# A change to a kernel

A Trainium2 kernel in Tile. Each change is traced through the code before it is run; then its result is given, and at the end why.

## The inputs

From the reference program:

~~~python
D_MODEL = 1024
BATCH = 1
SEQ = 512
DEPTH = 1
CONV_WIDTH_A = D_MODEL // 2
CONV_K = 3
N_HEADS = 8
HEAD_DIM = 64
N_KV_GROUPS = 2
HEADS_PER_GROUP = N_HEADS // N_KV_GROUPS
ATTN_WIDTH = N_HEADS * HEAD_DIM
KV_WIDTH = N_KV_GROUPS * HEAD_DIM
CMP_BLOCK = 32
CMP_STRIDE = 16
SEL_BLOCK = 64
N_SEL = 16
WINDOW = 512
Q_BLOCK = 128
N_NSA_BRANCH = 3
ROPE_THETA = 10000.0
D_FF = 2816
N_MERGE = 2
EPS = 1e-6
NEG = -1e30
FORCE = 1e9
SPLIT_SIZES = [CONV_WIDTH_A, CONV_WIDTH_A, CONV_WIDTH_A, ATTN_WIDTH] + [KV_WIDTH] * 6 + [N_NSA_BRANCH * N_HEADS, N_MERGE * D_MODEL]
IN_COLS = sum(SPLIT_SIZES)
kernel_name = "hybrid_shortconv_nsa_convffn_block"
_drawn_inputs = setup_inputs
def setup_inputs(seed: int = 0) -> dict:
    key = jax.random.key(seed)
    ks = jax.random.split(key, 24)
    L = DEPTH
    nrm = lambda k, shape, scale: jax.random.normal(k, shape, jnp.float32) * scale
    x = jax.random.normal(ks[0], (BATCH, SEQ, D_MODEL), jnp.float32)
    positions = (jnp.arange(SEQ, dtype=jnp.int32)[None, :] + jax.random.randint(ks[1], (BATCH, 1), 0, 1024, dtype=jnp.int32)).astype(jnp.int32)
    return {
        'x': x,
        'positions': positions,
        'norm1_g': 1.0 + nrm(ks[2], (L, D_MODEL), 0.02),
        'w_in': nrm(ks[3], (L, D_MODEL, IN_COLS), D_MODEL ** -0.5),
        'conv_a_w': nrm(ks[4], (L, CONV_K, CONV_WIDTH_A), CONV_K ** -0.5),
        'w_a_out': nrm(ks[5], (L, CONV_WIDTH_A, D_MODEL), CONV_WIDTH_A ** -0.5),
        'q_norm_g': 1.0 + nrm(ks[6], (L, HEAD_DIM), 0.02),
        'k_norm_g': 1.0 + nrm(ks[7], (L, N_NSA_BRANCH, HEAD_DIM), 0.02),
        'cmp_k_pe': nrm(ks[8], (L, CMP_BLOCK, HEAD_DIM), 0.1),
        'cmp_k_w1': nrm(ks[9], (L, CMP_BLOCK * HEAD_DIM, HEAD_DIM), (CMP_BLOCK * HEAD_DIM) ** -0.5),
        'cmp_k_w2': nrm(ks[10], (L, HEAD_DIM, HEAD_DIM), HEAD_DIM ** -0.5),
        'cmp_v_pe': nrm(ks[11], (L, CMP_BLOCK, HEAD_DIM), 0.1),
        'cmp_v_w1': nrm(ks[12], (L, CMP_BLOCK * HEAD_DIM, HEAD_DIM), (CMP_BLOCK * HEAD_DIM) ** -0.5),
        'cmp_v_w2': nrm(ks[13], (L, HEAD_DIM, HEAD_DIM), HEAD_DIM ** -0.5),
        'w_b_out': nrm(ks[14], (L, ATTN_WIDTH, D_MODEL), ATTN_WIDTH ** -0.5),
        'w_o': nrm(ks[15], (L, D_MODEL, D_MODEL), D_MODEL ** -0.5),
        'norm2_g': 1.0 + nrm(ks[16], (L, D_MODEL), 0.02),
        'w_ffn_in': nrm(ks[17], (L, D_MODEL, 2 * D_FF), D_MODEL ** -0.5),
        'ffn_conv_w': nrm(ks[18], (L, CONV_K, D_FF), CONV_K ** -0.5),
        'ffn_conv_b': nrm(ks[19], (L, D_FF), 0.02),
        'w_ffn_out': nrm(ks[20], (L, D_FF, D_MODEL), D_FF ** -0.5),
    }
def setup_inputs(seed=0):
    import zlib
    import numpy as np
    out = dict(_drawn_inputs(seed))
    spreads = {}
    factors = {'norm1_g': 2.953,
     'q_norm_g': 24.8,
     'k_norm_g': 24.663,
     'cmp_k_pe': 8.0,
     'cmp_v_pe': 30.57,
     'norm2_g': 13.837,
     'ffn_conv_b': 20.033}
    for name, (base, spread) in spreads.items():
        noise = np.random.default_rng([zlib.crc32(name.encode()), seed]).standard_normal(out[name].shape)
        drawn = base * np.exp(spread * noise) if base else spread * noise
        out[name] = __import__('jax').numpy.asarray(drawn.astype(out[name].dtype))
    for name, factor in factors.items():
        out[name] = (out[name] * factor).astype(out[name].dtype)
    return out
~~~

## The kernel

This version passes the check below.

~~~python
import math
from contextlib import ExitStack
import numpy as np
import concourse.bass as bass
import concourse.tile as tile
from concourse import mybir
from concourse._compat import with_exitstack
from concourse.masks import make_identity
F32 = mybir.dt.float32
F32R = mybir.dt.float32r
I32 = mybir.dt.int32
AF = mybir.ActivationFunctionType
ALU = mybir.AluOpType
AX = mybir.AxisListType
P = 128
D = 1024
S = 512
KD = D // P
NT = S // P
H = 8
G = 2
HG = H // G
HD = 64
HALF = HD // 2
CW = 512
ATT = H * HD
FF = 2816
NF = FF // P
CMPB = 32
STRIDE = 16
NC = S // STRIDE
EPS = 1e-6
NEG = -1e30
TWO_PI = 2.0 * math.pi
MAGIC = 12582912.0
C_Q = 512
C_V = C_Q + 256
C_G = C_V + 256
TOKC = C_G + 24
NW4 = 8
NWR = 3
NE = 3
NWU = 9
QT_ORDER = (0, 3, 2, 1)
NPT = 2
NF_T = 12
INV_FREQ = (10000.0 ** (-np.arange(HALF) / HALF)).astype(np.float32)
CH = ((0, 350), (350, 700), (700, TOKC))
G1, G2, CAW, FCW, FCB = 0, 8, 16, 28, 94
NPAR = 116
INV, GAIN, PE_, W2 = 0, 32, 288, 320
NPAR2 = 448
def _pieces(x, bits, n):
    out = []
    for _ in range(n - 1):
        e = math.floor(math.log2(abs(x)))
        q = 2.0 ** (e - bits + 1)
        c = math.floor(x / q) * q
        out.append(c)
        x -= c
    return out + [x]
@with_exitstack
def tile_block(ctx: ExitStack, tc: tile.TileContext, xT, pos, par, par2, w_tok, w_a3, w_gate, w_ao, w_bo, w_o,
               w_ff, w_dn, c_w1, out):
    nc = tc.nc
    sb = ctx.enter_context(tc.tile_pool(name="sb", bufs=1, side="left"))
    ps = ctx.enter_context(tc.tile_pool(name="ps", bufs=1, space=bass.MemoryType.PSUM))
    in_ctx = ExitStack()
    pa = in_ctx.enter_context(tc.tile_pool(name="pa", bufs=1, side="left"))
    at_ctx = ExitStack()
    pb = at_ctx.enter_context(tc.tile_pool(name="pb", bufs=1, side="right"))
    pr_ctx = ExitStack()
    pp = pr_ctx.enter_context(tc.tile_pool(name="pp", bufs=1, side="right"))
    def const(shape, name, dt=F32, pool=sb):
        return pool.tile(shape, dt, name=name, tag=name)
    def w_tmp(name, shape):
        t = pp.tile([P, TOKC], F32, name=name, tag="w4", bufs=NW4)
        v = t[:, :math.prod(shape)]
        if len(shape) == 2:
            v = v.rearrange("p (a b) -> p a b", a=shape[0])
        elif len(shape) == 3:
            v = v.rearrange("p (a b c) -> p a b c", a=shape[0], b=shape[1])
        return v
    def bank(tag, name, bufs):
        return ps.tile([P, 512], F32, name=name, tag=tag, bufs=bufs)
    def d_bank(name):
        return bank("d", name, 2)
    def s_bank(name):
        return bank("s", name, 3)
    def t_bank(name):
        return bank("t", name, 2)
    def o_bank(name):
        return bank("o", name, 1)
    def load_w(src, n, name, parts=1, pool=False):
        raw = sb.tile([P, TOKC], F32, name=f"wr_{name}", tag="wr", bufs=NWR)
        hi = sb.tile([P, TOKC], F32R, name=f"wh_{name}", tag="wh", bufs=2)
        lo = sb.tile([P, TOKC], F32R, name=f"wl_{name}", tag="wl", bufs=2)
        step = -(-n // parts)
        for a in range(0, n, step):
            b = min(n, a + step)
            nc.sync.dma_start(raw[:, a:b], src[:, a:b])
            nc.scalar.activation(hi[:, a:b], raw[:, a:b], AF.Copy)
            e = nc.gpsimd if pool else nc.vector
            e.tensor_sub(lo[:, a:b], raw[:, a:b], hi[:, a:b].bitcast(F32))
        return hi, lo
    ones = const([P, P], "ones")
    nc.gpsimd.memset(ones, 1.0)
    warm = const([P, 1], "warm")
    nc.scalar.activation(warm, ones[:, 0:1], AF.Exp)
    wu = d_bank("wu")
    for i in range(NWU):
        nc.tensor.matmul(wu[:, 0:P], ones, ones, start=True, stop=True)
    par_sb = const([P, NPAR], "par")
    nc.scalar.dma_start(par_sb, par)
    xg_h = const([P, KD, S], "xg_h", F32R, pa)
    xg_l = const([P, KD, S], "xg_l", F32R, pa)
    sq_sum = w_tmp("sq_sum", (S,))
    def tok_banks(rnd):
        return ([s_bank(f"pj_s{rnd}{i}") for i in range(3)] + [t_bank(f"pj_t{rnd}{i}") for i in range(2)] +
                [o_bank(f"pj_o{rnd}")])
    def tok_round(rnd, on_k=None):
        banks = tok_banks(rnd)
        for k in range(KD):
            if on_k:
                on_k(k)
            wh, wl = load_w(w_tok[k], TOKC, f"t{rnd}{k}", parts=3 if (rnd == 0 and k == 0) else 1)
            for j in range(2):
                tt = 2 * rnd + j
                ts_ = slice(tt * P, (tt + 1) * P)
                for c, (a, b) in enumerate(CH):
                    acc = banks[3 * j + c][:, :b - a]
                    nc.tensor.matmul(acc, xg_h[:, k, ts_], wh[:, a:b], start=k == 0, stop=False)
                    nc.tensor.matmul(acc, xg_l[:, k, ts_], wh[:, a:b], start=False, stop=False)
                    nc.tensor.matmul(acc, xg_h[:, k, ts_], wl[:, a:b], start=False, stop=k == KD - 1)
        return banks
    def prep_x(k):
        xr = w_tmp(f"xr{k}", (S,))
        nc.sync.dma_start(xr, xT[:, k, :])
        g = par_sb[:, G1 + k:G1 + k + 1]
        for c in ((slice(0, S // 2), slice(S // 2, S)) if k == 0 else (slice(0, S),)):
            nc.scalar.activation(xg_h[:, k, c], xr[:, c], AF.Copy, scale=g)
            nc.vector.scalar_tensor_tensor(xg_l[:, k, c], xr[:, c], g, xg_h[:, k, c].bitcast(F32),
                                           op0=ALU.mult, op1=ALU.subtract)
        if k == 0:
            nc.gpsimd.tensor_mul(sq_sum, xr, xr)
        else:
            sq = w_tmp(f"sq{k}", (S,))
            nc.scalar.activation(sq, xr, AF.Square)
            nc.gpsimd.tensor_add(sq_sum, sq_sum, sq)
    w1s = []
    for kv in range(2):
        w1s.append(w_tmp(f"w1_{kv}", (16, HD)))
    def on_k(k):
        prep_x(k)
        if k == 4:
            rotary_tables()
    pos_i = const([P, NT], "pos_i", I32, pp)
    nc.gpsimd.dma_start(pos_i, pos)
    par2_sb = const([P, NPAR2], "par2", F32, pp)
    nc.gpsimd.dma_start(par2_sb, par2)
    inv_sb = par2_sb[:, INV:INV + HALF]
    g_sb = par2_sb[:, GAIN:GAIN + 4 * HD].rearrange("p (a d) -> p a d", a=4)
    pe_sb = par2_sb[:, PE_:PE_ + 32].rearrange("p (a c) -> p a c", a=2)
    w2_sb = par2_sb[0:HD, W2:W2 + 2 * HD].rearrange("p (a c) -> p a c", a=2)
    tcos = const([P, 3, NT, HD], "tcos", F32, pp)
    tsin = const([P, 3, NT, HD], "tsin", F32, pp)
    def rotary_tables():
        pos_f = const([P, NT], "pos_f", F32, pp)
        nc.vector.tensor_copy(pos_f, pos_i)
        nc.vector.tensor_scalar(g_sb[:, 0], g_sb[:, 0], HD ** -0.5, None, op0=ALU.mult)
        ang = const([P, NT, HALF], "ang", F32, pp)
        n_t = const([P, NT, HALF], "n_t", F32, pp)
        sn = tsin[:, 2, :, HALF:]
        nc.gpsimd.tensor_tensor(ang, pos_f[:, :, None].to_broadcast([P, NT, HALF]),
                                inv_sb[:, None, :].to_broadcast([P, NT, HALF]), op=ALU.mult)
        nc.vector.tensor_scalar(n_t, ang, 1.0 / TWO_PI, MAGIC, op0=ALU.mult, op1=ALU.add)
        nc.vector.tensor_scalar(n_t, n_t, -MAGIC, None, op0=ALU.add)
        for c in _pieces(TWO_PI, 9, 4):
            nc.vector.scalar_tensor_tensor(ang, n_t, -c, ang, op0=ALU.mult, op1=ALU.add)
        nc.vector.tensor_scalar(ang, ang, 3.1415925, -3.1415925, op0=ALU.min, op1=ALU.max)
        hpi = const([P, 1], "hpi", F32, pp)
        nc.gpsimd.memset(hpi, math.pi / 2)
        nc.vector.scalar_tensor_tensor(n_t, ang, -1.0, ang, op0=ALU.mult, op1=ALU.max)
        nc.scalar.activation(sn, ang, AF.Sin)
        nc.scalar.activation(n_t, n_t, AF.Sin, bias=hpi, scale=-1.0)
        cs = n_t
        ns = ang
        nc.vector.tensor_scalar(ns, sn, -1.0, None, op0=ALU.mult)
        for i, gi in enumerate((0, 2, 3)):
            glo = g_sb[:, gi, None, 0:HALF].to_broadcast([P, NT, HALF])
            ghi = g_sb[:, gi, None, HALF:].to_broadcast([P, NT, HALF])
            nc.gpsimd.tensor_tensor(tcos[:, i, :, 0:HALF], cs, glo, op=ALU.mult)
            nc.gpsimd.tensor_tensor(tcos[:, i, :, HALF:], cs, ghi, op=ALU.mult)
            nc.gpsimd.tensor_tensor(tsin[:, i, :, 0:HALF], ns, ghi, op=ALU.mult)
            nc.gpsimd.tensor_tensor(tsin[:, i, :, HALF:], sn, glo, op=ALU.mult)
    banks0 = tok_round(0, on_k)
    for kv in range(2):
        nc.sync.dma_start(w1s[kv], c_w1[:, kv])
    ident = const([P, P], "ident")
    make_identity(nc, ident)
    causal = const([P, P], "causal", F32, pb)
    nc.gpsimd.memset(causal, 0.0)
    nc.gpsimd.affine_select(out=causal, in_=causal, compare_op=ALU.is_ge, fill=NEG, base=0,
                            pattern=[[-1, P]], channel_multiplier=1)
    cm_add = const([P, NT, NC], "cm_add", F32, pb)
    nc.gpsimd.memset(cm_add, 0.0)
    cm_one = const([P, NT, NC], "cm_one", F32, pb)
    nc.gpsimd.memset(cm_one, 1.0)
    for m, f in ((cm_add, NEG), (cm_one, 0.0)):
        nc.gpsimd.affine_select(out=m, in_=m, compare_op=ALU.is_ge, fill=f, base=-(CMPB - 1),
                                pattern=[[P, NT], [-STRIDE, NC]], channel_multiplier=1)
    mhalf = const([P, 12], "mhalf")
    nc.gpsimd.memset(mhalf, -0.5)
    def rsqrt(dst, src, n):
        nc.gpsimd.tensor_tensor(dst, src, mhalf[:, :n], op=ALU.pow)
    def row_scales(total, name, bank_of):
        pr = bank_of(f"pr_{name}")
        for t in range(NT):
            nc.tensor.matmul(pr[:, 2 * t:2 * t + 2], total[:, t * P:(t + 1) * P], ones[:, 0:2], start=True, stop=True)
        ms = sb.tile([P, NT], F32, name=f"ms_{name}", tag="ms")
        nc.vector.tensor_scalar(ms, pr[:, 0:2 * NT].rearrange("p (t two) -> p t two", two=2)[:, :, 0], 1.0 / D, EPS,
                                op0=ALU.mult, op1=ALU.add)
        r = sb.tile([P, NT], F32, name=f"r_{name}", tag=f"r_{name}")
        rsqrt(r, ms, NT)
        for t in range(NT):
            dg = sb.tile([P, P], F32, name=f"dg_{name}{t}", tag="dg", bufs=2)
            nc.vector.tensor_scalar(dg, ident, r[:, t:t + 1], None, op0=ALU.mult)
            nc.tensor.matmul(pr[:, t * P:(t + 1) * P], ones, dg, start=True, stop=True)
        rb = sb.tile([P, S], F32, name=f"rb_{name}", tag="rb")
        nc.scalar.activation(rb, pr, AF.Copy)
        return r, rb
    r1, r1b = row_scales(sq_sum, "n1", d_bank)
    r1sq = const([P, S], "r1sq", F32, pb)
    nc.gpsimd.tensor_mul(r1sq, r1b, r1b)
    def dense(acc, units, first=True, last=True):
        n = len(units)
        for i, (wh, wl, xh, xl) in enumerate(units):
            nc.tensor.matmul(acc, wh, xh, start=first and i == 0, stop=False)
            nc.tensor.matmul(acc, wl, xh, start=False, stop=False)
            nc.tensor.matmul(acc, wh, xl, start=False, stop=last and i == n - 1)
    def w_units(w, xh, xl, nk, k0=0, koff=0):
        wh, wl = w
        return [(wh[:, (koff + k) * P:(koff + k + 1) * P], wl[:, (koff + k) * P:(koff + k + 1) * P],
                 xh[:, k0 + k, :], xl[:, k0 + k, :]) for k in range(nk)]
    kHH = const([P, 4, NC + S], "kHH", F32R, pb)
    kL = const([P, 2, NC + S], "kL", F32R, pb)
    vc_t = const([HD, G, P], "vc_t", F32R, pb)
    kc2s = {}
    def compress_in(kv):
        U = S // 2 + 8
        w = load_w(w_a3[kv], D, f"kc{kv}")
        acc = d_bank(f"pkc{kv}")
        dense(acc, w_units(w, xg_h, xg_l, KD))
        kc2 = w_tmp(f"kc2_{kv}", (3, U))
        nc.gpsimd.memset(kc2, 0.0)
        nc.gpsimd.tensor_copy(kc2[:, 2, 0:16], pe_sb[:, kv])
        for g in range(G):
            for j in range(2):
                nc.vector.tensor_tensor(
                    kc2[j * HD:(j + 1) * HD, g, 0:S // 2],
                    acc[g * HD:(g + 1) * HD, :].rearrange("p (u two) -> p u two", two=2)[:, :, j],
                    r1b[g * HD:(g + 1) * HD, :].rearrange("p (u two) -> p u two", two=2)[:, :, j], op=ALU.mult)
        kc2s[kv] = kc2
    def compress(kv):
        kc2 = kc2s[kv]
        w1_sb = w1s[kv]
        ph = d_bank(f"ph{kv}")
        for kk in range(16):
            nc.tensor.matmul(ph[0:HD, 0:3 * NC], w1_sb[:, kk, :], kc2[:, :, kk:kk + 8 * (NC - 1) + 1:8],
                             start=kk == 0, stop=kk == 15)
        hb = pp.tile([HD, 3, 2 * NC], F32, name=f"hb{kv}", tag="hb")
        z, e, hid = (hb[:, i, :] for i in range(3))
        peb = pp.tile([HD, 1], F32, name=f"peb{kv}", tag="peb")
        nc.vector.tensor_copy(peb, ph[0:HD, 2 * NC:2 * NC + 1])
        nc.vector.tensor_scalar(z, ph[0:HD, 0:2 * NC], peb, None, op0=ALU.add)
        nc.scalar.activation(e, z, AF.Tanh, scale=0.5)
        nc.vector.tensor_scalar(e, e, 0.5, 0.5, op0=ALU.mult, op1=ALU.add)
        nc.vector.tensor_mul(hid, z, e)
        pc = d_bank(f"pc{kv}")
        if kv == 0:
            nc.tensor.matmul(pc[0:2 * NC, 0:HD], hid, w2_sb[:, kv, :], start=True, stop=True)
            kc = pp.tile([2 * NC, HD], F32, name="kcmp", tag="kcmp")
            nc.vector.tensor_copy(kc, pc[0:2 * NC, 0:HD])
            s_ = pp.tile([2 * NC, HD], F32, name="kcmp2", tag="kcmp2")
            ss = pp.tile([2 * NC, 2], F32, name="kss", tag="kss")
            nc.gpsimd.tensor_mul(s_, kc, kc)
            nc.vector.reduce_sum(ss[:, 0:1], s_, axis=AX.X)
            nc.vector.tensor_scalar(ss[:, 0:1], ss[:, 0:1], 1.0 / HD, EPS, op0=ALU.mult, op1=ALU.add)
            nc.gpsimd.tensor_tensor(ss[:, 1:2], ss[:, 0:1], mhalf[0:2 * NC, 0:1], op=ALU.pow)
            nc.vector.scalar_tensor_tensor(kc, kc, ss[:, 1:2], g_sb[0:2 * NC, 1, :], op0=ALU.mult, op1=ALU.mult)
            st = pp.tile([2 * NC, 2 * HD], F32R, name="kst", tag="kst")
            nc.vector.tensor_copy(st[:, 0:HD], kc)
            nc.vector.tensor_sub(st[:, HD:], kc, st[:, 0:HD].bitcast(F32))
            pt = d_bank("pkt")
            nc.tensor.transpose(pt[:, 0:2 * NC], st.bitcast(F32), ident[0:2 * NC, 0:2 * NC])
            for g in range(G):
                gs = slice(g * NC, (g + 1) * NC)
                nc.vector.tensor_copy(kHH[0:HD, g, 0:NC], pt[0:HD, gs])
                nc.vector.tensor_copy(kHH[HD:, g, 0:NC], pt[0:HD, gs])
                nc.vector.tensor_copy(kL[g * HD:(g + 1) * HD, 0, 0:NC], pt[HD:, gs])
        else:
            hd2 = pp.tile([HD, G, 2 * NC], F32, name="hd2", tag="hd2")
            for i in range(2):
                nc.vector.tensor_copy(hd2[:, :, i * NC:(i + 1) * NC], hid.rearrange("p (g n) -> p g n", g=G))
            for g in range(G):
                nc.tensor.matmul(pc[0:2 * NC, g * HD:(g + 1) * HD], hd2[:, g], w2_sb[:, kv, :], start=True, stop=True)
            for g in range(G):
                src = pc[0:2 * NC, g * HD:(g + 1) * HD]
                nc.vector.tensor_copy(vc_t[:, g, 0:HD], src)
                nc.vector.tensor_sub(vc_t[:, g, HD:], src, vc_t[:, g, 0:HD].bitcast(F32))
    v_t = const([P, NT, 4, P], "v_t", F32R, pb)
    gate_n = const([P, NT, 3 * H], "gate_n", F32, pb)
    qT = {}
    def evac(tt, banks):
        a = w_tmp(f"qkv{tt}", (TOKC,))
        for c, (lo, hi) in enumerate(CH):
            nc.scalar.activation(a[:, lo:hi], banks[c][:, :hi - lo], AF.Copy, scale=r1[:, tt:tt + 1])
        return a
    def qkv(tt, a, tp):
        qk = a[:, 0:C_V].rearrange("p (h d) -> p h d", d=HD)
        vv = a[:, C_V:C_G].rearrange("p (h d) -> p h d", d=HD)
        nc.scalar.activation(v_t[:, tt, :, 0:HD], vv, AF.Copy)
        nc.vector.tensor_sub(v_t[:, tt, :, HD:], vv, v_t[:, tt, :, 0:HD].bitcast(F32))
        gt = gate_n[:, tt, :]
        nc.scalar.activation(gt, a[:, C_G:TOKC], AF.Tanh, scale=0.5)
        nc.vector.tensor_scalar(gt, gt, 0.5, 0.5, op0=ALU.mult, op1=ALU.add)
        t2 = w_tmp(f"t2_{tt}", (12, HD))
        nc.scalar.activation(t2, qk, AF.Square)
        st = pp.tile([P, 2, 12], F32, name=f"qst{tt}", tag="qst", bufs=2)
        nc.vector.reduce_sum(st[:, 0], t2, axis=AX.X)
        nc.vector.tensor_scalar(st[:, 0], st[:, 0], 1.0 / HD, EPS, op0=ALU.mult, op1=ALU.add)
        rsqrt(st[:, 1], st[:, 0], 12)
        t1 = w_tmp(f"t1_{tt}", (12, HD))
        t2 = w_tmp(f"t2b_{tt}", (12, HD))
        k4 = lambda t: t[:, 8:12].rearrange("p (b g) d -> p b g d", b=2)
        bq = lambda tab, lo, hi: tab[:, 0, tt, None, lo:hi].to_broadcast([P, 8, hi - lo])
        bk = lambda tab, lo, hi: tab[:, 1:3, tt, None, lo:hi].to_broadcast([P, 2, 2, hi - lo])
        nc.vector.tensor_tensor(t1[:, 0:8], qk[:, 0:8], bq(tcos, 0, HD), op=ALU.mult)
        nc.vector.tensor_tensor(k4(t1), k4(qk), bk(tcos, 0, HD), op=ALU.mult)
        for o, i in ((0, HALF), (HALF, 0)):
            nc.gpsimd.tensor_tensor(t2[:, 0:8, o:o + HALF], qk[:, 0:8, i:i + HALF], bq(tsin, o, o + HALF),
                                    op=ALU.mult)
            nc.gpsimd.tensor_tensor(k4(t2)[:, :, :, o:o + HALF], k4(qk)[:, :, :, i:i + HALF],
                                    bk(tsin, o, o + HALF), op=ALU.mult)
        nc.vector.tensor_add(t1, t1, t2)
        nc.vector.tensor_tensor(t1, t1, st[:, 1, :, None].to_broadcast([P, 12, HD]), op=ALU.mult)
        spq = w_tmp(f"spq{tt}", (8, P))
        spk = w_tmp(f"spk{tt}", (4, P))
        both = lambda t: t.rearrange("p (b g) d -> p b g d", g=G)
        for g in range(G):
            hi, lo = slice(g * HD, (g + 1) * HD), slice((1 - g) * HD, (2 - g) * HD)
            for sp, src in ((spq[:, 4 * g:4 * g + 4], t1[:, 4 * g:4 * g + 4]),
                            (both(spk)[:, :, g], both(t1[:, 8:12])[:, :, g])):
                nc.scalar.activation(sp[:, :, hi].bitcast(F32R), src, AF.Copy)
                nc.vector.tensor_sub(sp[:, :, lo].bitcast(F32R), src, sp[:, :, hi])
        q = pb.tile([P, H, P], F32R, name=f"qT{tt}", tag="qT", bufs=NT)
        qT[tt] = q
        for b in range(3):
            pt = tp(f"pqt{tt}{b}")
            pv = pt.rearrange("p (h t) -> p h t", h=4)
            for i in range(4):
                src = spq[:, 4 * b + i, :] if b < 2 else spk[:, i, :]
                nc.tensor.transpose(pv[:, i, :], src, ident)
            if b < 2:
                nc.scalar.activation(q[:, 4 * b:4 * b + 4, :], pv, AF.Copy)
            else:
                ks = slice(NC + tt * P, NC + (tt + 1) * P)
                k2 = both(pv)
                for g in range(G):
                    hi, lo = slice(g * HD, (g + 1) * HD), slice((1 - g) * HD, (2 - g) * HD)
                    nc.vector.tensor_copy(both(kHH)[0:HD, :, g, ks], k2[hi, :, g])
                    nc.scalar.activation(both(kHH)[HD:, :, g, ks], k2[hi, :, g], AF.Copy)
                    nc.vector.tensor_copy(kL[hi, :, ks], k2[lo, :, g])
    yb_h = const([P, 4, S], "yb_h", F32R, pa)
    yb_l = const([P, 4, S], "yb_l", F32R, pa)
    def attend(pt_, g, qt):
        nk = (qt + 1) * P
        off = NC if qt < NT - 1 else 0
        q = qT[qt]
        hs = slice(g * HD, (g + 1) * HD)
        gates = gate_n[:, qt, g * HG * 3:(g + 1) * HG * 3].rearrange("p (h b) -> p h b", b=3)
        tag = f"{g}{qt}"
        def small(name, n, dt=F32):
            return pt_.tile([P, HG, n], dt, name=f"{name}{tag}", tag=name, bufs=2)
        def scores(w, i, br, a, b):
            h = g * HG + i
            nc.tensor.matmul(w, q[:, h, :], kHH[:, 2 * br + g, a:b], start=True, stop=False)
            nc.tensor.matmul(w, q[hs, h, :], kL[hs, br, a:b], start=False, stop=True)
        def scale_of(sums, br):
            nc.vector.reciprocal(sums, sums)
            nc.vector.tensor_mul(sums, sums, gates[:, :, br:br + 1])
        xc = small("xc", NC)
        if off == 0:
            pcm = t_bank(f"pcm{tag}").rearrange("p (h c) -> p h c", c=P)
            for i in range(HG):
                scores(pcm[:, i, 0:NC], i, 0, 0, NC)
            nc.vector.tensor_tensor(xc, pcm[:, :, 0:NC], cm_add[:, qt, None, :].to_broadcast([P, HG, NC]), op=ALU.add)
        acc = o_bank(f"po{tag}")
        for br in range(2):
            o = off if br == 0 else 0
            e = pt_.tile([P, HG, S], F32, name=f"e{tag}{br}", tag="e", bufs=NE)
            mx = small(f"mx{br}", 1)
            sums = small(f"sums{br}", 1)
            for i in range(HG):
                sc = s_bank(f"sc{tag}{i}{br}")
                scores(sc[:, 0:o + nk], i, br, NC - o, NC + nk)
                if o:
                    nc.vector.tensor_add(xc[:, i, :], sc[:, 0:NC], cm_add[:, qt, :])
                dg = sc[:, o + nk - P:o + nk]
                nc.vector.tensor_add(dg, dg, causal)
                nc.vector.tensor_reduce(mx[:, i], sc[:, o:o + nk], axis=AX.X, op=ALU.max, negate=True)
                nc.scalar.activation(e[:, i, 0:nk], sc[:, o:o + nk], AF.Exp, bias=mx[:, i], accum_out=sums[:, i])
            scale_of(sums, 1 + br)
            for i in range(HG):
                v = e[:, i, 0:nk]
                nc.scalar.activation(v, v, AF.Copy, scale=sums[:, i])
            if br == 0:
                mc = small("mc", 1)
                sc_ = small("sumc", 1)
                nc.vector.tensor_reduce(mc[:, :, 0], xc, axis=AX.X, op=ALU.max)
                nc.vector.tensor_tensor(xc, xc, mc.to_broadcast([P, HG, NC]), op=ALU.subtract)
                nc.scalar.activation(xc, xc, AF.Exp)
                nc.vector.reduce_sum(sc_[:, :, 0], xc, axis=AX.X)
                scale_of(sc_, 0)
                nc.gpsimd.tensor_tensor(xc, xc, cm_one[:, qt, None, :].to_broadcast([P, HG, NC]), op=ALU.mult)
                nc.gpsimd.tensor_tensor(xc, xc, sc_.to_broadcast([P, HG, NC]), op=ALU.mult)
                xs = small("xs", 2 * NC, F32R)
                nc.scalar.activation(xs[:, :, 0:NC], xc, AF.Copy)
                nc.vector.tensor_sub(xs[:, :, NC:], xc, xs[:, :, 0:NC].bitcast(F32))
                pt = t_bank(f"ptc{tag}")
                for i in range(HG):
                    nc.tensor.transpose(pt[0:2 * NC, i * P:(i + 1) * P], xs[:, i, :].bitcast(F32), ident)
                pc = pt_.tile([2 * NC, 512], F32R, name=f"pc{tag}", tag="pc", bufs=1)
                nc.scalar.activation(pc, pt[0:2 * NC, :], AF.Copy)
                nc.tensor.matmul(acc, vc_t[:, g, :], pc, start=True, stop=False)
            for kt in range(qt + 1):
                pt = t_bank(f"pt{tag}{kt}{br}")
                for i in range(HG):
                    nc.tensor.transpose(pt[:, i * P:(i + 1) * P], e[:, i, kt * P:(kt + 1) * P], ident)
                ph = pt_.tile([P, 512], F32R, name=f"ph{tag}{kt}{br}", tag="pth", bufs=NPT)
                pl = pt_.tile([P, 512], F32R, name=f"pl{tag}{kt}{br}", tag="ptl", bufs=NPT)
                nc.scalar.activation(ph, pt, AF.Copy)
                nc.vector.tensor_sub(pl, pt, ph.bitcast(F32))
                w = v_t[:, kt, 2 * br + g, :]
                nc.tensor.matmul(acc, w, ph, start=False, stop=False)
                nc.tensor.matmul(acc, w, pl, start=False, stop=kt == qt and br == 1)
        tmp = pt_.tile([HD, 512], F32, name=f"yt{tag}", tag="yt", bufs=1)
        nc.scalar.activation(tmp, acc[HD:, :], AF.Copy)
        yo = pt_.tile([P, 2, P], F32, name=f"yo{tag}", tag="yo", bufs=1)
        av = acc[0:HD, :].rearrange("p (a b t) -> p a b t", a=2, b=2)
        tv = tmp.rearrange("p (a b t) -> p a b t", a=2, b=2)
        for b in range(2):
            nc.vector.tensor_add(yo[b * HD:(b + 1) * HD], av[:, :, b], tv[:, :, b])
        dst = (slice(None), slice(2 * g, 2 * g + 2), slice(qt * P, (qt + 1) * P))
        nc.scalar.activation(yb_h[dst], yo, AF.Copy)
        nc.gpsimd.tensor_sub(yb_l[dst], yo, yb_h[dst].bitcast(F32))
    ya_h = const([P, 4, S], "ya_h", F32R, pa)
    ya_l = const([P, 4, S], "ya_l", F32R, pa)
    def causal_conv(dst, u, w, bias=None):
        if bias is None:
            nc.vector.tensor_scalar(dst, u[:, 0:S], w[:, 0:1], None, op0=ALU.mult)
        else:
            nc.vector.tensor_scalar(dst, u[:, 0:S], w[:, 0:1], bias, op0=ALU.mult, op1=ALU.add)
        nc.vector.scalar_tensor_tensor(dst, u[:, 1:S + 1], w[:, 1:2], dst, op0=ALU.mult, op1=ALU.add)
        nc.vector.scalar_tensor_tensor(dst, u[:, 2:S + 2], w[:, 2:3], dst, op0=ALU.mult, op1=ALU.add)
    def f_tile(name):
        return pa.tile([P, S + 2], F32, name=name, tag="f", bufs=NF_T)
    def conv_tile(i):
        accs = []
        for j in (1, 2, 0):
            w = load_w(w_a3[2 + 3 * i + j], D, f"a{i}{j}", pool=True)
            acc = d_bank(f"pa{i}{j}")
            dense(acc, w_units(w, xg_h, xg_l, KD))
            if j == 1:
                cs_ = f_tile(f"cs{i}")[:, 0:S]
                nc.vector.tensor_mul(cs_, acc, r1sq)
            elif j == 2:
                u = f_tile(f"u{i}")
                nc.gpsimd.memset(u[:, 0:2], 0.0)
                nc.vector.tensor_mul(u[:, 2:], acc, cs_)
                t = f_tile(f"ct{i}")[:, 0:S]
                causal_conv(t, u, par_sb[:, CAW + 3 * i:CAW + 3 * i + 3])
                nc.gpsimd.tensor_mul(t, t, r1b)
            else:
                nc.vector.tensor_mul(t, acc, t)
                nc.scalar.activation(ya_h[:, i, :], t, AF.Copy)
                nc.vector.tensor_sub(ya_l[:, i, :], t, ya_h[:, i, :].bitcast(F32))
    def gate_tile(j, t):
        w = load_w(w_gate[j], D, f"g{j}", pool=True)
        acc = d_bank(f"pg{j}")
        dense(acc, w_units(w, xg_h, xg_l, KD))
        nc.vector.tensor_mul(t, acc, r1b)
        nc.scalar.activation(t, t, AF.Tanh, scale=0.5)
    mix_a = {}
    def mix_a_pair(i):
        for j in (2 * i, 2 * i + 1):
            mix_a[j] = f_tile(f"ma{j}")[:, 0:S]
            gate_tile(j, mix_a[j])
        w = load_w(w_ao[i], D, f"ao{i}", pool=True)
        for n, j in enumerate((2 * i, 2 * i + 1)):
            acc = d_bank(f"pma{j}")
            dense(acc, w_units(w, ya_h, ya_l, 4, koff=4 * n))
            nc.vector.scalar_tensor_tensor(mix_a[j], mix_a[j], 1.0, acc, op0=ALU.add, op1=ALU.mult)
    a0 = evac(0, banks0[0:3])
    a1 = evac(1, banks0[3:6])
    compress_in(0)
    compress_in(1)
    compress(0)
    compress(1)
    qkv(0, a0, d_bank)
    qkv(1, a1, d_bank)
    banks1 = tok_round(1)
    a2 = evac(2, banks1[0:3])
    a3 = evac(3, banks1[3:6])
    qkv(2, a2, t_bank)
    qkv(3, a3, t_bank)
    pr_ctx.close()
    pt_ = at_ctx.enter_context(tc.tile_pool(name="pt", bufs=1, side="right"))
    for qt in QT_ORDER:
        for g in range(G):
            attend(pt_, g, qt)
    for i in range(4):
        conv_tile(i)
    for i in range(4):
        mix_a_pair(i)
    tb = {}
    for j in range(NF_T - 9):
        tb[j] = f_tile(f"tb{j}")[:, 0:S]
        gate_tile(KD + j, tb[j])
    at_ctx.close()
    px = ctx.enter_context(tc.tile_pool(name="px", bufs=1, side="right"))
    x1 = const([P, KD, S], "x1", F32, px)
    x1g_h = const([P, KD, S], "x1g_h", F32R, px)
    x1g_l = const([P, KD, S], "x1g_l", F32R, px)
    sq2 = const([P, S], "sq2", F32, px)
    mx_ctx = ExitStack()
    pc = mx_ctx.enter_context(tc.tile_pool(name="pc", bufs=1, side="right"))
    mix_h = const([P, KD, S], "mix_h", F32R, pc)
    mix_l = const([P, KD, S], "mix_l", F32R, pc)
    for i in range(4):
        for j in (2 * i, 2 * i + 1):
            if j not in tb:
                tb[j] = pc.tile([P, S], F32, name=f"tb{j}", tag="tb", bufs=2)
                gate_tile(KD + j, tb[j])
        w = load_w(w_bo[i], D, f"bo{i}")
        for n, j in enumerate((2 * i, 2 * i + 1)):
            acc = t_bank(f"pmb{j}")
            dense(acc, w_units(w, yb_h, yb_l, 4, koff=4 * n))
            m = tb[j]
            nc.vector.scalar_tensor_tensor(m, m, 1.0, acc, op0=ALU.add, op1=ALU.mult)
            nc.gpsimd.tensor_add(m, m, mix_a[j])
            nc.scalar.activation(mix_h[:, j, :], m, AF.Copy, scale=0.5)
            nc.vector.scalar_tensor_tensor(mix_l[:, j, :], m, 0.5, mix_h[:, j, :].bitcast(F32),
                                           op0=ALU.mult, op1=ALU.subtract)
    in_ctx.close()
    nc.sync.dma_start(x1, xT)
    for j in range(KD):
        w = load_w(w_o[j], D, f"o{j}")
        acc = d_bank(f"po_{j}")
        dense(acc, w_units(w, mix_h, mix_l, KD))
        g = par_sb[:, G2 + j:G2 + j + 1]
        xj = x1[:, j, :]
        nc.vector.tensor_add(xj, xj, acc)
        nc.scalar.activation(x1g_h[:, j, :], xj, AF.Copy, scale=g)
        nc.vector.scalar_tensor_tensor(x1g_l[:, j, :], xj, g, x1g_h[:, j, :].bitcast(F32),
                                       op0=ALU.mult, op1=ALU.subtract)
        if j == 0:
            nc.gpsimd.tensor_mul(sq2, xj, xj)
        else:
            sq = pc.tile([P, S], F32, name=f"sqb{j}", tag="tb", bufs=2)
            nc.gpsimd.tensor_mul(sq, xj, xj)
            nc.gpsimd.tensor_add(sq2, sq2, sq)
    mx_ctx.close()
    _, r2b = row_scales(sq2, "n2", t_bank)
    pf = ctx.enter_context(tc.tile_pool(name="pf", bufs=1, side="left"))
    a_h = const([P, NF, S], "a_h", F32R, pf)
    a_l = const([P, NF, S], "a_l", F32R, pf)
    c_bufs = []
    for i in range(2):
        u = const([P, S + 2], f"c{i}", F32, pf)
        nc.gpsimd.memset(u[:, 0:2], 0.0)
        c_bufs.append(u)
    for f in range(NF):
        u = c_bufs[f % 2]
        w = load_w(w_ff[f, 0], D, f"fg{f}")
        acc = s_bank(f"pfg{f}")
        dense(acc, w_units(w, x1g_h, x1g_l, KD))
        nc.vector.tensor_mul(u[:, 2:], acc, r2b)
        cv = pf.tile([P, S], F32, name=f"cv{f}", tag="cv", bufs=2)
        causal_conv(cv, u, par_sb[:, FCW + 3 * f:FCW + 3 * f + 3], par_sb[:, FCB + f:FCB + f + 1])
        nc.scalar.activation(cv, cv, AF.Silu)
        w = load_w(w_ff[f, 1], D, f"fu{f}")
        acc = d_bank(f"pfu{f}")
        dense(acc, w_units(w, x1g_h, x1g_l, KD))
        up = pf.tile([P, S], F32, name=f"up{f}", tag="up", bufs=2)
        nc.vector.tensor_mul(up, acc, r2b)
        nc.gpsimd.tensor_mul(up, up, cv)
        nc.scalar.activation(a_h[:, f, :], up, AF.Copy)
        nc.vector.tensor_sub(a_l[:, f, :], up, a_h[:, f, :].bitcast(F32))
    for j in range(KD):
        acc = d_bank(f"pdn{j}")
        for k0 in range(0, NF, KD):
            n = min(KD, NF - k0)
            w = load_w(w_dn[j, :, k0 * P:(k0 + n) * P], n * P, f"dn{j}{k0}")
            dense(acc, w_units(w, a_h, a_l, n, k0=k0), first=k0 == 0, last=k0 + n == NF)
        y = pf.tile([P, S], F32, name=f"y{j}", tag="y", bufs=2)
        nc.vector.tensor_add(y, acc, x1[:, j, :])
        nc.sync.dma_start(out[j], y)
def _tiles(w):
    k, n = w.shape
    return w.reshape(k // P, P, n // P, P).transpose(2, 1, 0, 3).reshape(n // P, P, k)
def _layout(x, positions, norm1_g, w_in, conv_a_w, w_a_out, q_norm_g, k_norm_g, cmp_k_pe, cmp_k_w1, cmp_k_w2,
            cmp_v_pe, cmp_v_w1, cmp_v_w2, w_b_out, w_o, norm2_g, w_ffn_in, ffn_conv_w, ffn_conv_b, w_ffn_out):
    w = w_in[0]
    cols = lambda a, n: w[:, a:a + n]
    q0 = 3 * CW
    kc, vc, ksl, vsl, kwn, vwn = (cols(q0 + ATT + i * P, P) for i in range(6))
    g0 = q0 + ATT + 6 * P
    tok = np.concatenate([cols(q0, ATT), ksl, kwn, vsl, vwn, cols(g0, 3 * H)], axis=1)
    a_b, a_c, a_x = (_tiles(cols(i * CW, CW)) for i in range(3))
    conv = np.stack([a_b, a_c, a_x], axis=1).reshape(-1, P, D)
    chan = lambda v: v.reshape(-1, P).T
    taps = lambda v: v.reshape(3, -1, P).transpose(2, 1, 0).reshape(P, -1)
    par = [chan(norm1_g[0]), chan(norm2_g[0]), taps(conv_a_w[0]), taps(ffn_conv_w[0]), chan(ffn_conv_b[0])]
    pair = lambda v: v.reshape(16, 2 * HD, -1).transpose(1, 0, 2)
    two = lambda t: t.reshape(-1, 2, P, t.shape[2]).transpose(0, 2, 1, 3).reshape(-1, P, 2 * t.shape[2])
    rows = lambda v: np.broadcast_to(v.reshape(1, -1), (P, v.size))
    w2 = np.concatenate([cmp_k_w2[0], cmp_v_w2[0]], axis=1)
    par2 = [rows(INV_FREQ), rows(q_norm_g), rows(k_norm_g[0]), pair(cmp_k_pe[0])[:, :, 0], pair(cmp_v_pe[0])[:, :, 0],
            np.concatenate([w2, np.zeros_like(w2)], axis=0)]
    ff = w_ffn_in[0]
    return dict(
        xT=x[0].T.reshape(KD, P, S).transpose(1, 0, 2),
        pos=positions[0].reshape(NT, P).T,
        par=np.concatenate(par, axis=1),
        par2=np.concatenate(par2, axis=1),
        w_tok=tok.reshape(KD, P, TOKC),
        w_a3=np.concatenate([_tiles(kc), _tiles(vc), conv], axis=0),
        w_gate=_tiles(cols(g0 + 3 * H, 2 * D)),
        w_ao=two(_tiles(w_a_out[0])),
        w_bo=two(_tiles(w_b_out[0])),
        w_o=_tiles(w_o[0]),
        w_ff=np.stack([_tiles(ff[:, :FF]), _tiles(ff[:, FF:])], axis=1),
        w_dn=_tiles(w_ffn_out[0]),
        c_w1=np.stack([pair(cmp_k_w1[0]), pair(cmp_v_w1[0])], axis=1),
    )
def kernel(**inputs):
    import concourse.bacc as bacc
    from concourse.bass_utils import run_bass_kernel_spmd
    nc = bacc.Bacc("TRN2", target_bir_lowering=False, num_devices=1)
    arrays, args = {}, {}
    for name, a in _layout(**{n: np.asarray(v) for n, v in inputs.items()}).items():
        a = np.ascontiguousarray(a)
        arrays[f"in_{name}_dram"] = a
        args[name] = nc.dram_tensor(f"in_{name}_dram", a.shape, mybir.dt.from_np(a.dtype), kind="ExternalInput").ap()
    args["out"] = nc.dram_tensor("out_0_dram", (KD, P, S), F32, kind="ExternalOutput").ap()
    with tile.TileContext(nc, schedule_with_timeline_sim=True) as tc:
        tile_block(tc, **args)
    r = run_bass_kernel_spmd(nc, [arrays], core_ids=[0])
    y = r.results[0]["out_0_dram"]
    return y.reshape(D, S).T.reshape(1, S, D)
~~~

## The check

Each version is built for the chip and then run in the instruction-level simulator with its race detector on. The run must end, and the outputs must be finite and agree with the reference within bounds. A version can fail by a data race, a semaphore race, a deadlock, NaN or inf, wrong values, a read of memory that it has not written, or a refusal by the build. The simulator fills memory that was never written with NaN and refuses most reads of bytes that still belong to an earlier tile. Tile gives a tile its slot at its first write; tiles of one tag take their slots in the order in which the code first writes them, while other ready work may be reordered; a deadlock over slots is found when the kernel is built. The race detector takes semaphore waits and drains, with what follows from them, as order. Queue order serves between TensorE's matmuls and transposes, except in the row-tile case below; on another engine it does not order a compute instruction's write after an earlier compute instruction's read, whatever the distance. It also counts as data races, when nothing orders them, two engines on one PSUM bank and 32-partition quadrant, reads included; two matmuls from different row tiles of one tiling mode into one bank and quadrant; and two Pool instructions in which different Q7 cores both read or both write the same 16 partitions, the cores being counted from each operand's start partition. A wait on an engine's compute instruction covers its earlier compute instructions. Most reads of SBUF or PSUM bytes last written under another tensor's name are refused, padding included.

## Change 1, to the kernel above

~~~diff
--- before.py
+++ after.py
@@ -183,6 +183,7 @@
         nc.vector.scalar_tensor_tensor(n_t, ang, -1.0, ang, op0=ALU.mult, op1=ALU.max)
         nc.scalar.activation(sn, ang, AF.Sin)
         nc.scalar.activation(n_t, n_t, AF.Sin, bias=hpi, scale=-1.0)
+        nc.scalar.activation(warm, ones[:, 0:1], AF.Tanh)
         cs = n_t
         ns = ang
         nc.vector.tensor_scalar(ns, sn, -1.0, None, op0=ALU.mult)
@@ -213,7 +214,7 @@
     nc.gpsimd.memset(mhalf, -0.5)
     def rsqrt(dst, src, n):
         nc.gpsimd.tensor_tensor(dst, src, mhalf[:, :n], op=ALU.pow)
-    def row_scales(total, name, bank_of):
+    def row_scales(total, name, bank_of, dg):
         pr = bank_of(f"pr_{name}")
         for t in range(NT):
             nc.tensor.matmul(pr[:, 2 * t:2 * t + 2], total[:, t * P:(t + 1) * P], ones[:, 0:2], start=True, stop=True)
@@ -222,14 +223,14 @@
                                 op0=ALU.mult, op1=ALU.add)
         r = sb.tile([P, NT], F32, name=f"r_{name}", tag=f"r_{name}")
         rsqrt(r, ms, NT)
+        nc.vector.tensor_tensor(dg, ident[:, None, :].to_broadcast([P, NT, P]), r[:, :, None].to_broadcast([P, NT, P]),
+                                op=ALU.mult)
         for t in range(NT):
-            dg = sb.tile([P, P], F32, name=f"dg_{name}{t}", tag="dg", bufs=2)
-            nc.vector.tensor_scalar(dg, ident, r[:, t:t + 1], None, op0=ALU.mult)
-            nc.tensor.matmul(pr[:, t * P:(t + 1) * P], ones, dg, start=True, stop=True)
+            nc.tensor.matmul(pr[:, t * P:(t + 1) * P], ones, dg[:, t, :], start=True, stop=True)
         rb = sb.tile([P, S], F32, name=f"rb_{name}", tag="rb")
         nc.scalar.activation(rb, pr, AF.Copy)
         return r, rb
-    r1, r1b = row_scales(sq_sum, "n1", d_bank)
+    r1, r1b = row_scales(sq_sum, "n1", d_bank, w_tmp("dg_n1", (NT, P)))
     r1sq = const([P, S], "r1sq", F32, pb)
     nc.gpsimd.tensor_mul(r1sq, r1b, r1b)
     def dense(acc, units, first=True, last=True):
@@ -244,7 +245,7 @@
                  xh[:, k0 + k, :], xl[:, k0 + k, :]) for k in range(nk)]
     kHH = const([P, 4, NC + S], "kHH", F32R, pb)
     kL = const([P, 2, NC + S], "kL", F32R, pb)
-    vc_t = const([HD, G, P], "vc_t", F32R, pb)
+    vc_t = const([P, G, P], "vc_t", F32R, pb)
     kc2s = {}
     def compress_in(kv):
         U = S // 2 + 8
@@ -261,53 +262,51 @@
                     acc[g * HD:(g + 1) * HD, :].rearrange("p (u two) -> p u two", two=2)[:, :, j],
                     r1b[g * HD:(g + 1) * HD, :].rearrange("p (u two) -> p u two", two=2)[:, :, j], op=ALU.mult)
         kc2s[kv] = kc2
-    def compress(kv):
-        kc2 = kc2s[kv]
-        w1_sb = w1s[kv]
-        ph = d_bank(f"ph{kv}")
-        for kk in range(16):
-            nc.tensor.matmul(ph[0:HD, 0:3 * NC], w1_sb[:, kk, :], kc2[:, :, kk:kk + 8 * (NC - 1) + 1:8],
-                             start=kk == 0, stop=kk == 15)
-        hb = pp.tile([HD, 3, 2 * NC], F32, name=f"hb{kv}", tag="hb")
-        z, e, hid = (hb[:, i, :] for i in range(3))
-        peb = pp.tile([HD, 1], F32, name=f"peb{kv}", tag="peb")
-        nc.vector.tensor_copy(peb, ph[0:HD, 2 * NC:2 * NC + 1])
-        nc.vector.tensor_scalar(z, ph[0:HD, 0:2 * NC], peb, None, op0=ALU.add)
+    def compress():
+        ph = d_bank("ph")
+        hb = pp.tile([HD, 3, 2, 2 * NC], F32, name="hb", tag="hb")
+        z, e, hid = (hb[:, i] for i in range(3))
+        peb = pp.tile([HD, 2], F32, name="peb", tag="peb")
+        for kv in range(2):
+            h = ph[0:HD, kv * P:(kv + 1) * P]
+            for kk in range(16):
+                nc.tensor.matmul(h[:, 0:3 * NC], w1s[kv][:, kk, :], kc2s[kv][:, :, kk:kk + 8 * (NC - 1) + 1:8],
+                                 start=kk == 0, stop=kk == 15)
+            nc.vector.tensor_copy(peb[:, kv:kv + 1], h[:, 2 * NC:2 * NC + 1])
+            nc.vector.tensor_scalar(z[:, kv], h[:, 0:2 * NC], peb[:, kv:kv + 1], None, op0=ALU.add)
         nc.scalar.activation(e, z, AF.Tanh, scale=0.5)
         nc.vector.tensor_scalar(e, e, 0.5, 0.5, op0=ALU.mult, op1=ALU.add)
         nc.vector.tensor_mul(hid, z, e)
-        pc = d_bank(f"pc{kv}")
-        if kv == 0:
-            nc.tensor.matmul(pc[0:2 * NC, 0:HD], hid, w2_sb[:, kv, :], start=True, stop=True)
-            kc = pp.tile([2 * NC, HD], F32, name="kcmp", tag="kcmp")
-            nc.vector.tensor_copy(kc, pc[0:2 * NC, 0:HD])
-            s_ = pp.tile([2 * NC, HD], F32, name="kcmp2", tag="kcmp2")
-            ss = pp.tile([2 * NC, 2], F32, name="kss", tag="kss")
-            nc.gpsimd.tensor_mul(s_, kc, kc)
-            nc.vector.reduce_sum(ss[:, 0:1], s_, axis=AX.X)
-            nc.vector.tensor_scalar(ss[:, 0:1], ss[:, 0:1], 1.0 / HD, EPS, op0=ALU.mult, op1=ALU.add)
-            nc.gpsimd.tensor_tensor(ss[:, 1:2], ss[:, 0:1], mhalf[0:2 * NC, 0:1], op=ALU.pow)
-            nc.vector.scalar_tensor_tensor(kc, kc, ss[:, 1:2], g_sb[0:2 * NC, 1, :], op0=ALU.mult, op1=ALU.mult)
-            st = pp.tile([2 * NC, 2 * HD], F32R, name="kst", tag="kst")
-            nc.vector.tensor_copy(st[:, 0:HD], kc)
-            nc.vector.tensor_sub(st[:, HD:], kc, st[:, 0:HD].bitcast(F32))
-            pt = d_bank("pkt")
-            nc.tensor.transpose(pt[:, 0:2 * NC], st.bitcast(F32), ident[0:2 * NC, 0:2 * NC])
-            for g in range(G):
-                gs = slice(g * NC, (g + 1) * NC)
-                nc.vector.tensor_copy(kHH[0:HD, g, 0:NC], pt[0:HD, gs])
-                nc.vector.tensor_copy(kHH[HD:, g, 0:NC], pt[0:HD, gs])
-                nc.vector.tensor_copy(kL[g * HD:(g + 1) * HD, 0, 0:NC], pt[HD:, gs])
-        else:
-            hd2 = pp.tile([HD, G, 2 * NC], F32, name="hd2", tag="hd2")
-            for i in range(2):
-                nc.vector.tensor_copy(hd2[:, :, i * NC:(i + 1) * NC], hid.rearrange("p (g n) -> p g n", g=G))
-            for g in range(G):
-                nc.tensor.matmul(pc[0:2 * NC, g * HD:(g + 1) * HD], hd2[:, g], w2_sb[:, kv, :], start=True, stop=True)
-            for g in range(G):
-                src = pc[0:2 * NC, g * HD:(g + 1) * HD]
-                nc.vector.tensor_copy(vc_t[:, g, 0:HD], src)
-                nc.vector.tensor_sub(vc_t[:, g, HD:], src, vc_t[:, g, 0:HD].bitcast(F32))
+        pc = d_bank("pc")
+        nc.tensor.matmul(pc[0:2 * NC, 0:HD], hid[:, 0], w2_sb[:, 0, :], start=True, stop=True)
+        kc = pp.tile([2 * NC, HD], F32, name="kcmp", tag="kcmp")
+        nc.vector.tensor_copy(kc, pc[0:2 * NC, 0:HD])
+        hd4 = pp.tile([HD, G, 4, NC], F32, name="hd4", tag="hd4")
+        hv = hid[:, 1].rearrange("p (g n) -> p g n", g=G)
+        for i in range(4):
+            nc.gpsimd.tensor_copy(hd4[:, :, i], hv)
+        for g in range(G):
+            src = pc[:, (1 + g) * HD:(2 + g) * HD]
+            nc.tensor.matmul(src, hd4[:, g].rearrange("p a n -> p (a n)"), w2_sb[:, 1, :], start=True, stop=True)
+            nc.vector.tensor_copy(vc_t[:, g, 0:HD], src)
+            nc.vector.tensor_sub(vc_t[:, g, HD:], src, vc_t[:, g, 0:HD].bitcast(F32))
+        s_ = pp.tile([2 * NC, HD], F32, name="kcmp2", tag="kcmp2")
+        ss = pp.tile([2 * NC, 2], F32, name="kss", tag="kss")
+        nc.gpsimd.tensor_mul(s_, kc, kc)
+        nc.vector.reduce_sum(ss[:, 0:1], s_, axis=AX.X)
+        nc.vector.tensor_scalar(ss[:, 0:1], ss[:, 0:1], 1.0 / HD, EPS, op0=ALU.mult, op1=ALU.add)
+        nc.gpsimd.tensor_tensor(ss[:, 1:2], ss[:, 0:1], mhalf[0:2 * NC, 0:1], op=ALU.pow)
+        nc.vector.scalar_tensor_tensor(kc, kc, ss[:, 1:2], g_sb[0:2 * NC, 1, :], op0=ALU.mult, op1=ALU.mult)
+        st = pp.tile([2 * NC, 2 * HD], F32R, name="kst", tag="kst")
+        nc.vector.tensor_copy(st[:, 0:HD], kc)
+        nc.vector.tensor_sub(st[:, HD:], kc, st[:, 0:HD].bitcast(F32))
+        pt = pc[:, 3 * HD:4 * HD]
+        nc.tensor.transpose(pt, st.bitcast(F32), ident[0:2 * NC, 0:2 * NC])
+        for g in range(G):
+            gs = slice(g * NC, (g + 1) * NC)
+            nc.vector.tensor_copy(kHH[0:HD, g, 0:NC], pt[0:HD, gs])
+            nc.vector.tensor_copy(kHH[HD:, g, 0:NC], pt[0:HD, gs])
+            nc.vector.tensor_copy(kL[g * HD:(g + 1) * HD, 0, 0:NC], pt[HD:, gs])
     v_t = const([P, NT, 4, P], "v_t", F32R, pb)
     gate_n = const([P, NT, 3 * H], "gate_n", F32, pb)
     qT = {}
@@ -428,11 +427,15 @@
                 nc.scalar.activation(xs[:, :, 0:NC], xc, AF.Copy)
                 nc.vector.tensor_sub(xs[:, :, NC:], xc, xs[:, :, 0:NC].bitcast(F32))
                 pt = t_bank(f"ptc{tag}")
-                for i in range(HG):
-                    nc.tensor.transpose(pt[0:2 * NC, i * P:(i + 1) * P], xs[:, i, :].bitcast(F32), ident)
-                pc = pt_.tile([2 * NC, 512], F32R, name=f"pc{tag}", tag="pc", bufs=1)
-                nc.scalar.activation(pc, pt[0:2 * NC, :], AF.Copy)
-                nc.tensor.matmul(acc, vc_t[:, g, :], pc, start=True, stop=False)
+                for a in range(2):
+                    nc.tensor.transpose(pt[:, a * P:(a + 1) * P],
+                                        xs[:, 2 * a:2 * a + 2, :].rearrange("p h c -> p (h c)").bitcast(F32), ident)
+                pc = pt_.tile([P, 2, P], F32R, name=f"pc{tag}", tag="pc", bufs=1)
+                nc.scalar.activation(pc, pt[:, 0:2 * P].rearrange("p (a t) -> p a t", a=2), AF.Copy)
+                a4 = acc.rearrange("p (a b t) -> p a b t", a=2, b=2)
+                for b in range(2):
+                    rows = slice(b * HD, (b + 1) * HD)
+                    nc.tensor.matmul(a4[:, :, b], vc_t[rows, g, :], pc[rows], start=True, stop=False)
             for kt in range(qt + 1):
                 pt = t_bank(f"pt{tag}{kt}{br}")
                 for i in range(HG):
@@ -505,8 +508,7 @@
     a1 = evac(1, banks0[3:6])
     compress_in(0)
     compress_in(1)
-    compress(0)
-    compress(1)
+    compress()
     qkv(0, a0, d_bank)
     qkv(1, a1, d_bank)
     banks1 = tok_round(1)
@@ -570,8 +572,9 @@
             sq = pc.tile([P, S], F32, name=f"sqb{j}", tag="tb", bufs=2)
             nc.gpsimd.tensor_mul(sq, xj, xj)
             nc.gpsimd.tensor_add(sq2, sq2, sq)
+    dg = pc.tile([P, S], F32, name="dg_n2", tag="tb", bufs=2).rearrange("p (t q) -> p t q", t=NT)
+    _, r2b = row_scales(sq2, "n2", t_bank, dg)
     mx_ctx.close()
-    _, r2b = row_scales(sq2, "n2", t_bank)
     pf = ctx.enter_context(tc.tile_pool(name="pf", bufs=1, side="left"))
     a_h = const([P, NF, S], "a_h", F32R, pf)
     a_l = const([P, NF, S], "a_l", F32R, pf)
~~~

### Trace

1. The diff, hunk by hunk.
- Hunk 1: a second ScalarE write of `warm`, with `AF.Tanh`, in `rotary_tables`.
- Hunks 2-3: `row_scales` takes `dg` as an argument, [P, NT, P], written by one VectorE op. For n1 it is a new tile of tag `w4`. Tag `dg` in `sb` goes away.
- Hunk 4: `vc_t` grows from 64 to 128 partitions, with the same bytes per partition.
- Hunk 5: `compress` handles both kv at once, with one bank `ph` and one bank `pc` (tag `d`), and `hd4` replaces `hd2`. The key transpose lands in `pc[:, 192:256]`.
- Hunk 6: in `attend`, two transposes replace four. `pc` becomes [P, 2, P], and two matmuls `a4[:, :, b]` with `start=True` write `acc` (tag `o`).
- Hunk 7: one call `compress()`.
- Hunk 8: `dg_n2` of tag `tb`, and `row_scales` moves before `mx_ctx.close()`.

2. `warm`. It reads `ones[:, 0:1]`, written by the memset at the top. Its ScalarE neighbours are the two Sin activations, which touch `tsin`, `ang` and `n_t`, not `warm`. Tile tracks the second write on the same tile, and nothing reads `warm`.

3. Values of `dg`. `dg[p, t, q] = ident[p, q] * r[p, t]`. Both inputs are in SBUF and start at partition 0. The matmul gives `pr[m, t*128+q] = r[q, t]`, as before. `ident` is made before the call. The four matmuls are start-and-stop groups on columns 0, 128, 256 and 384, and none accumulates.

4. Slots of `w4`, 8 of them. Can `dg_n1` close a cycle? At its write `w1_0` and `w1_1` may be live, and the `sq_sum`, `xr` and `sq` tiles are done. `dg_n1` is released after four matmuls that need only `pr`, a `d` bank taken earlier. It is first written before `qkv0`, `qkv1`, `kc2_0` and `kc2_1`.

With the merged `compress`, the live set is `w1_0`, `w1_1`, `qkv0`, `qkv1`, `kc2_0` and `kc2_1`, six of eight. `compress` takes no `w4` tile, and its 32 first matmuls free four slots. It needs two `d` banks: `pkc0` and `pkc1` are freed by the VectorE multiplies in `compress_in`, and `ph` and `pc` then fit in `bufs=2`. No cycle forms.

5. `dg_n2`, tag `tb`, `bufs=2`, [P, S] like the `sqb` tiles. `sqb6` and `sqb7` are released by `tensor_add(sq2, sq2, sq)`, which precedes `r`. The tile is written whole, 4 × 128 columns, before the matmuls read it.

6. Bank `ph`. kv=0 accumulates 16 matmuls in columns 0:96 on partitions 0:64, with `start` at kk=0. kv=1 does the same in columns 128:224. The Trainium skill, PSUM — Partial Sum Buffer, states that a first matmul clears the written-bits of the whole bank on the quadrants it writes and leaves the data alone. Does kv=1 harm kv=0? The kv=0 group has ended by then, since matmuls complete in program order. Its columns 0:65 are only read afterwards. Tile orders the VectorE reads against TensorE writes within one PSUM tile. `z[:, kv]` is [64, 64], matching `h[:, 0:64]`.

7. Bank `pc`. The writes are the key matmul (columns 0:64, 64 partitions), the value matmuls (64:128 and 128:192, 128 partitions) and the transpose (192:256, 128 partitions). All stationary operands start at partition 0 with 64 rows, so one row tile serves them all. `hd4[:, g]` flattens to 128 columns, four copies of 32 blocks, so `vc_t` rows 0:32, 32:64, 64:96 and 96:128 are equal. The GpSimd copies are SBUF to SBUF with source and destination at partition 0, so each core keeps its 16 partitions. `hd4` is written whole by i = 0..3. Space grows by 768 bytes for `hb` and 512 for `hd4`, while tag `dg` returns 1024.

8. Layout in `attend`. `xs[:, 2a:2a+2, :]` is 128 columns: head 2a (hi 32, lo 32), then head 2a+1. After the transpose, `pt` rows 0:64 hold head 2a and rows 64:128 hold head 2a+1. So `pc[rows b, a, t]` is head 2a+b. `a4[:, a, b, t]` is column 256a + 128b + t, the column of head 2a+b. The indices agree with the later `ph` and `pl` matmuls.

9. Row tiles of the two new matmuls. For b=0, `vc_t[0:64, g, :]` and `pc[0:64]` start at partition 0, with K=64 and M=128. For b=1 they start at partition 64, with the same K and M. The Trainium skill, TensorE: Matmul & The Clock Gate, says the row of the tile position follows the operands' start partition, and that matmuls in distinct row groups run concurrently. These are therefore row tiles 0 and 64 of one tiling mode.

Both write `acc`, one bank, on all four quadrants: columns 0:128 and 256:384 for b=0, and 128:256 and 384:512 for b=1. Is there an order between them? They follow each other on the TensorE queue and share the input `pc`, written by one activation, so no new wait falls before b=1. Tile gives two TensorE instructions queue order only, and the check does not accept queue order across row tiles. Disjoint columns do not help, since the conflict is per bank and quadrant.

Compare `scores`: its K=64 matmul at row 64 follows a K=128 matmul, another tiling mode. For `pcm` every K=64 matmul of one g uses the same `hs`. The removed single matmul used row tile 0 alone. The new pair is a race, first met at qt=0, g=0, br=0, and present in all eight calls.

10. Written-bits of the same pair. b=0 with `start=True` clears the bank and sets columns 0:128 and 256:384. b=1 with `start=True` clears the whole bank again on all four quadrants and sets 128:256 and 384:512. The next line, `matmul(acc, w, ph, start=False, stop=False)`, covers 512 columns. It overwrites where the bit is clear, so heads 0 and 2 of each group lose their compressed term. For qt=0 rows from token 31 onward carry that term. This gives wrong values at the end of the run, unless the simulator objects at that matmul.

11. Legality of the new operands. The output `a4[:, :, b]` has two runs of 128 with step 256 inside one bank. The moving operand has 256 F32R columns, and the row position 64 is among the allowed starts. The transposes read contiguous [128, 128] views. The printed lines show no refusal by the build, though the strided output with an F32R row tile is new.

12. Weighing. Steps 2 to 8 close. Two faults sit in one loop. The row-tile conflict of step 9 arises at the b=1 matmul of the first `attend` call and holds on every schedule, as no wait separates the pair. The lost partial sums of step 10 take effect one `acc` matmul later. The forecast is a data race on the `o` bank, reported before the wrong values.

Verdict before the run: it fails with a data race (chance of passing: 3 in 100).

### Result

The version failed with a data race.

~~~text
PsumBankConflict: PSUM bank conflict (core 0): PE WRITE(po00_1024) and the earlier PE WRITE(po00_1024) both use PSUM bank 7, partitions 0-31, and nothing orders them: the earlier instruction is PE instruction #586 and engine PE is only synchronized with PE instructions through #577. PSUM collision: two Tensor Engine matmuls from different row tiles (stationary operands at SBUF partitions 0 and 64, tiling mode 64x128) write the same PSUM bank quadrant (partitions 0-127 and 0-127) without ordering. The PE array runs different row tiles of one tiling mode concurrently; on trn2 this is NRT error 1004 (PSUM_COLLISION) at 4 or more fp32 columns per matmul and silently wrong sums at 1-2 columns.
Prior Instruction I-1080 :  PE Matmult wait:S[Activation_49]>=126 out=[dt.float32@po00_1024_set:[[512, 128], [256, 2], [1, 128]]] in=[dt.float32r@pc00_1078_set:[[256, 64], [1, 256]], dt.float32r@vc_t_432_set:[[256, 64], [1, 128]]] start_tensor_calc=True stop_tensor_calc=False tile_size=(64, 128) tile_position=(0, 0) 
Current Instruction I-1081 :  PE Matmult out=[dt.float32@po00_1024_set+128:[[512, 128], [256, 2], [1, 128]]] in=[dt.float32r@pc00_1078_set+16384:[[256, 64], [1, 256]], dt.float32r@vc_t_432_set+16384:[[256, 64], [1, 128]]] start_tensor_calc=True stop_tensor_calc=False tile_size=(64, 128) tile_position=(64, 0) 
~~~

## Trying a fix

Step 9 found it: I-1080 and I-1081 are its b=0 and b=1 matmuls, tile positions (0, 0) and (64, 0), both writing `po00_1024` in bank 7. One K=128 matmul over a block-diagonal `pc` removes both the pair and step 10's second clear.

~~~diff
--- before.py
+++ after.py
@@ -200,4 +200,6 @@
     ident = const([P, P], "ident")
     make_identity(nc, ident)
+    halves = const([P, 2], "halves")
+    nc.vector.reduce_sum(halves, ident.rearrange("p (b q) -> p b q", b=2), axis=AX.X)
     causal = const([P, P], "causal", F32, pb)
     nc.gpsimd.memset(causal, 0.0)
@@ -431,10 +433,10 @@
                     nc.tensor.transpose(pt[:, a * P:(a + 1) * P],
                                         xs[:, 2 * a:2 * a + 2, :].rearrange("p h c -> p (h c)").bitcast(F32), ident)
-                pc = pt_.tile([P, 2, P], F32R, name=f"pc{tag}", tag="pc", bufs=1)
-                nc.scalar.activation(pc, pt[:, 0:2 * P].rearrange("p (a t) -> p a t", a=2), AF.Copy)
-                a4 = acc.rearrange("p (a b t) -> p a b t", a=2, b=2)
+                pc = pt_.tile([P, 512], F32R, name=f"pc{tag}", tag="pc", bufs=1)
+                p4 = pc.rearrange("p (a b t) -> p a b t", a=2, b=2)
                 for b in range(2):
-                    rows = slice(b * HD, (b + 1) * HD)
-                    nc.tensor.matmul(a4[:, :, b], vc_t[rows, g, :], pc[rows], start=True, stop=False)
+                    nc.scalar.activation(p4[:, :, b], pt[:, 0:2 * P].rearrange("p (a t) -> p a t", a=2), AF.Copy,
+                                         scale=halves[:, b:b + 1])
+                nc.tensor.matmul(acc, vc_t[:, g, :], pc, start=True, stop=False)
             for kt in range(qt + 1):
                 pt = t_bank(f"pt{tag}{kt}{br}")
~~~

`halves` is 1 on one half of the partitions and 0 on the other, so each column block of `pc` keeps one head and zeros elsewhere. One full-height matmul then starts all 512 columns, leaving no second row tile and no second clear. `pc` returns to 2048 bytes per partition, its size before the change, and `halves` fits in the freed `dg` space. The remaining risk is an unseen fault later, in `dg_n2` or in the values. Chance of passing: 90 in 100.

The patched version passed the check.

The run confirms that without the second row tile and step 10's second clear nothing else in change 1 trips the check, `dg_n2` and the values included; the patched version was not run on a chip. The patch cures the fault. It gives up the two half-width matmuls and adds a second activation that writes `pc` in each `attend` call, but keeps the two transposes and the merged `compress`. `halves` and the block-diagonal `pc` were tested only together.

## Why change 1 failed

The rule that decides the case comes from the message and from the Trainium skill, PSUM — Partial Sum Buffer: different row tiles of one tiling mode run concurrently and may not write one bank and quadrant unordered, disjoint columns included. On a chip the harm is real as well. Before the change one matmul, in one row tile, wrote all 512 columns of `acc`, so queue order with the later `ph` and `pl` matmuls served.

The trace in hindsight. Step 9 decided the case and holds: the run shows row tiles 0 and 64 in one bank. Its claim that no wait falls before b=1 rested on the shared input `pc` and on how Tile treats two TensorE instructions; I-1081 carries none. Step 11's doubt about the strided output with an F32R row tile is settled for the build, which accepted it. The slot counts of steps 4 and 5 led to no deadlock. Step 10's lost partial sums follow from the written-bit rule but were never run: the race ended the first run, and the patched version has a single `start=True` matmul on `acc`.

To carry over. When a change puts matmuls into different row tiles of one tiling mode (here by splitting one matmul into two whose operands start at partitions 0 and 64), check whether their outputs share a PSUM bank and quadrant with only queue order between them. Check also that no matmul carries `start=True` into a bank and quadrant where another group is still to be accumulated onto.
